# A change to a kernel

A Trainium2 kernel in Tile. Each change is traced through the code before it is run; then its result is given, and at the end why.

## The inputs

From the reference program:

~~~python
D_MODEL = 2048
BATCH = 1
SEQ = 256
DEPTH = 1
GRID_W = 64
MEM_LEN = 256
ATT_HEAD_DIM = 128
ATT_WIDTH = D_MODEL // 2
ATT_HEADS = ATT_WIDTH // ATT_HEAD_DIM
ATT_KV_HEADS = 2
Q_BLOCK = 128
ROPE_THETA = 10000.0
ML_WIDTH = D_MODEL - ATT_WIDTH
ML_HEADS = 4
ML_V_DIM = ML_WIDTH // ML_HEADS
ML_QK_DIM = ML_V_DIM // 2
ML_CHUNK = 64
MIX_WIDTH = ATT_WIDTH + ML_WIDTH
IN_SPLITS = (ATT_WIDTH, ATT_KV_HEADS * ATT_HEAD_DIM, ATT_KV_HEADS * ATT_HEAD_DIM,
             ML_HEADS * ML_QK_DIM, ML_HEADS * ML_QK_DIM, ML_WIDTH, ML_WIDTH,
             2 * ML_HEADS, 2 * ML_HEADS)
IN_TOTAL = sum(IN_SPLITS)
XA_HEADS = 4
XA_HEAD_DIM = D_MODEL // XA_HEADS
PEER_HEADS = 8
PEER_NKEYS = 128
PEER_EXPERTS = PEER_NKEYS * PEER_NKEYS
PEER_TOPK = 16
PEER_QDIM = 256
PEER_BLOCK = 128
ALPHA = (2.0 * DEPTH) ** 0.25
BETA = (8.0 * DEPTH) ** -0.25
LN_EPS = 1e-5
RMS_EPS = 1e-6
kernel_name = "hybrid_attn_mlstm_peer_encoder"
_first_inputs = setup_inputs
~~~

The reference program's inputs, by name, type and shape:

~~~text
x: float32 [1, 256, 2048]
mem: float32 [1, 256, 2048]
w_in: float32 [1, 2048, 4624]
b_igate: float32 [1, 2, 4]
b_fgate: float32 [1, 2, 4]
att_q_norm: float32 [1, 128]
att_k_norm: float32 [1, 128]
ml_norm: float32 [1, 1024]
w_out: float32 [1, 2048, 2048]
ln1_g: float32 [1, 2048]
ln1_b: float32 [1, 2048]
xa_wq: float32 [1, 2048, 2048]
xa_wk: float32 [1, 2048, 2048]
xa_wv: float32 [1, 2048, 2048]
xa_wo: float32 [1, 2048, 2048]
ln2_g: float32 [1, 2048]
ln2_b: float32 [1, 2048]
peer_wq: float32 [1, 2048, 2048]
peer_subkeys: float32 [1, 8, 2, 128, 128]
peer_u: float32 [1, 16384, 2048]
peer_v: float32 [1, 16384, 2048]
ln3_g: float32 [1, 2048]
ln3_b: float32 [1, 2048]
~~~

## The kernel

This version passes the check below. Parts that the changes do not touch are left out, as marked.

~~~python
import math
from collections import deque
from contextlib import ExitStack
import concourse.bass as bass
import concourse.tile as tile
from concourse import mybir
from concourse.masks import make_identity
# ... lines 8 to 13 stand in the diff
P = 128
T = 256
NT = 2
D = 2048
KT = D // P
ALPHA = 2.0 ** 0.25
LN_EPS = 1e-5
RMS_EPS = 1e-6
NEG = -1.0e30
# ... lines 23 to 28 stand in the diff
         dbg=None, nq=NQ):
    nc = tc.nc
    V, S, G, PE = nc.vector, nc.scalar, nc.gpsimd, nc.tensor
    dbg = dbg or {}
    def dump(name, ap):
        if name in dbg:
            nc.sync.dma_start(dbg[name], ap)
    ctx = ExitStack()
    def pool(name, bufs=1, space=None, stack=ctx):
        kw = {"space": space} if space is not None else {}
        return stack.enter_context(tc.tile_pool(name=name, bufs=bufs, **kw))
    PS = bass.MemoryType.PSUM
    cp = pool("const")
# ... lines 42 to 44 left out
    hi_p = pool("hi", 3)
    lo_p = pool("lo", 3)
    ps_tp = pool("ps_tp", 2, PS)
    ps_ms = pool("ps_ms", 2, PS)
    ps_pj = pool("ps_pj", 4, PS)
    dram = pool("dram", 1, bass.MemoryType.DRAM)
    def tp_tile(name):
        return ps_tp.tile([P, 512], F32, name=name, tag="tp")
    def ms_tile(name):
        return ps_ms.tile([P, 512], F32, name=name, tag="ms")
    def pj_tile(name):
        return ps_pj.tile([P, 512], F32, name=name, tag="pj")
    def raw_tile(name):
        return raw_p.tile([P, 2048], F32, name=name, tag="raw")
    S.preload_act_table_set("natural_log_exp_and_others")
    ident = cp.tile([P, P], F32, name="ident")
    make_identity(nc, ident)
    iota = cp.tile([P, P], F32, name="iota")
    G.iota(iota, [[1, P]], channel_multiplier=0, allow_small_or_imprecise_dtypes=True)
    eps_c = cp.tile([P, 2], F32, name="eps_c")
    G.memset(eps_c[:, 0:1], RMS_EPS)
    G.memset(eps_c[:, 1:2], LN_EPS)
    def copy_on(eng, dst, src):
        if eng == 0:
            S.copy(dst, src)
        else:
            V.tensor_copy(dst, src)
    def split(hi, lo, src):
        S.copy(hi, src)
        V.tensor_tensor(lo, src, hi.bitcast(F32), ALU.subtract)
    def rsqrt(dst, src, scale, eps_ap, tmp_pool, n, nm):
        v = tmp_pool.tile([P, n], F32, name=f"rsv_{nm}", tag=f"rsv{n}")
        t = tmp_pool.tile([P, n], F32, name=f"rst_{nm}", tag=f"rst{n}")
        V.tensor_scalar(v, src, scale, eps_ap, ALU.mult, ALU.add)
        S.activation(t, v, AF.Ln)
        S.activation(dst, t, AF.Exp, scale=-0.5)
        V.tensor_tensor(t, dst, dst, ALU.mult)
        V.tensor_tensor(t, t, v, ALU.mult)
        V.tensor_scalar(t, t, -0.5, 1.5, ALU.mult, ALU.add)
        V.tensor_tensor(dst, dst, t, ALU.mult)
    def new_op(p, nm):
        return (p.tile([P, KT, T], F32R, name=nm + "_h", tag="oph"),
                p.tile([P, KT, T], F32R, name=nm + "_l", tag="opl"))
    def op_chunk(op, src, kg, nm, parts=1):
        xs = raw_tile(f"{nm}s{kg}")[:, :1024].rearrange("p (k t) -> p k t", k=4)
        n = 4 // parts
        for i in range(parts):
            k = slice(i * n, i * n + n)
            nc.sync.dma_start(xs[:, k, :], src[kg][:, k, :])
            ko = slice(kg * 4 + i * n, kg * 4 + i * n + n)
            split(op[0][:, ko, :], op[1][:, ko, :], xs[:, k, :])
    def proj_gen(op, w, width, nm, consumer, ps_tile=None, before=None):
        ps = [(ps_tile or pj_tile)(f"{nm}_ps{t}") for t in range(NT)]
        for kg in range(4):
            if before is not None:
                before(kg)
            raw = raw_tile(f"{nm}_r{kg}").rearrange("p (k c) -> p k c", k=4)[:, :, :width]
            if before is not None and kg == 0:
                for k2 in range(4):
                    nc.scalar.dma_start(raw[:, k2, :], w[kg][:, k2, :])
            else:
                nc.sync.dma_start(raw, w[kg])
            for k2 in range(2):
                hi = hi_p.tile([P, 1024], F32R, name=f"{nm}_h{kg}{k2}", tag="hi")
                lo = lo_p.tile([P, 1024], F32R, name=f"{nm}_l{kg}{k2}", tag="lo")
                hv = hi.rearrange("p (k c) -> p k c", k=2)[:, :, :width]
                lv = lo.rearrange("p (k c) -> p k c", k=2)[:, :, :width]
                if before is not None and kg == 0:
                    for kk in range(2):
                        split(hv[:, kk, :], lv[:, kk, :], raw[:, 2 * k2 + kk, :])
                else:
                    split(hv, lv, raw[:, 2 * k2:2 * k2 + 2, :])
                for kk in range(2):
                    k = kg * 4 + k2 * 2 + kk
                    st, sp = k == 0, k == KT - 1
                    for t in range(NT):
                        s = slice(t * P, (t + 1) * P)
                        PE.matmul(ps[t][:, :width], op[0][:, k, s], hv[:, kk, :], start=st, stop=False)
                        PE.matmul(ps[t][:, :width], op[1][:, k, s], hv[:, kk, :], start=False, stop=False)
                    for t in range(NT):
                        s = slice(t * P, (t + 1) * P)
                        PE.matmul(ps[t][:, :width], op[0][:, k, s], lv[:, kk, :], start=False, stop=sp)
            if kg == 3:
                late.append(lambda: consumer(ps))
            yield
    late = deque()
    side = deque()
    def flush():
        while late:
            late.popleft()()
    def step(n, q=side, fl=True):
        if fl:
            flush()
        while n > 0 and q:
            if next(q[0], "end") == "end":
# ... lines 140 to 142 left out
    def proj(*a, n=0, **k):
        g = proj_gen(*a, **k)
        for i, _ in enumerate(g):
            step(n, fl=i < 3)
    def proj_pair(a, b, lead):
        ga, gb = proj_gen(*a), proj_gen(*b)
        for g, n in ((ga, lead), (gb, lead), (ga, 4 - lead), (gb, 4 - lead)):
            for _ in range(n):
                next(g)
                flush()
# ... lines 153 to 163 left out
    hA = acc_p.tile([P, NT, D], F32, name="hA", tag="acc")
# ... lines 165 to 169 left out
    G.memset(mva[:, :, :, 256:257], 1.0)
    def to_hA(c0):
        def f(ps):
            for t in range(NT):
                copy_on(t, hA[:, t, c0:c0 + 512], ps[t])
        return f
    def softmax_rows(sp, p, nblk, scale, nm):
        mx = ap2x.tile([P, nblk], F32, name=f"mx{nm}", tag=f"mx{nblk}")
        ls = ap2x.tile([P, nblk], F32, name=f"ls{nm}", tag=f"ls{nblk}")
        V.tensor_reduce(mx, sp, AX.X, ALU.max)
        V.tensor_scalar(mx, mx, -scale, None, ALU.mult)
        for j in range(nblk):
            S.activation(p[:, j, :], sp[:, j, :], AF.Exp, bias=mx[:, j:j + 1], scale=scale,
                         accum_out=ls[:, j:j + 1])
        V.reciprocal(ls, ls)
        for j in range(nblk):
            V.tensor_scalar(p[:, j, :], p[:, j, :], ls[:, j:j + 1], None, ALU.mult)
    ap2x = ap2
    def rope(parts, heads, nm):
        nh_ = len(heads)
        ss = ap_.tile([P, NT, nh_], F32, name=f"ss{nm}")
        for tt in range(NT):
            for i, h in enumerate(heads):
                scr = ap2.tile([P, 256], F32, name=f"sq{nm}{tt}{h}", tag="sq")
                S.activation(scr[:, :P], hA[:, tt, h * P:(h + 1) * P], AF.Square,
                             accum_out=ss[:, tt, i:i + 1])
            yield
        rs = ap_.tile([P, NT, nh_], F32, name=f"rs{nm}")
        rsqrt(rs.rearrange("p a b -> p (a b)"), ss.rearrange("p a b -> p (a b)"),
              1.0 / P, eps_c[:, 0:1], ap_, NT * nh_, nm)
        for tt in range(NT):
            i0 = 0
            for h0, nh, w_ in parts:
                qv = hA[:, tt, h0 * P:(h0 + nh) * P].rearrange("p (h f) -> p h f", h=nh)
                V.tensor_tensor(qv, qv, rs[:, tt, i0:i0 + nh].unsqueeze(2).to_broadcast([P, nh, P]), ALU.mult)
# ... lines 205 to 209 left out
                for g_ in range(2):
                    for hf in range(2):
                        G.tensor_tensor(t6[:, :, g_, hf, :], q6[:, :, g_, 1 - hf, :],
                                        s6[:, g_, hf, :].unsqueeze(1).to_broadcast([P, nh, 32]), ALU.mult)
                V.tensor_tensor(t1, qv, tabc[:, w_, tt].unsqueeze(1).to_broadcast([P, nh, P]), ALU.mult)
                V.tensor_tensor(qv, t1, t2, ALU.add)
                i0 += nh
                yield
    kT = ap_.tile([P, 2, T], F32, name="kT")
    def gqa(hps):
        def heads_T(dst, h0, nm):
            tp = tp_tile(nm)
# ... lines 222 to 230 left out
        for hp in hps:
# ... lines 232 to 236 left out
            for tt in range(NT):
                sp = ms_tile(f"gsp{hp}{tt}")
# ... lines 239 to 261 left out
    def mgates():
# ... lines 263 to 266 left out
        rows = raw_tile("gate_rows")
        li, lf, b = (rows[:4, i * 512:(i + 1) * 512].rearrange("p (a b) -> p a b", a=2) for i in range(3))
        zz = rows[:4, 1536:1536 + T]
        for dst, c0 in ((li, 0), (lf, 8)):
# ... lines 271 to 305 left out
        G.affine_select(msk[:, 0, :], msk[:, 0, :], pattern=[[1, P]], compare_op=ALU.is_ge, fill=NEG,
                        base=0, channel_multiplier=-1)
        G.affine_select(msk[:, 1, :], msk[:, 1, :], pattern=[[-1, P]], compare_op=ALU.is_ge, fill=NEG,
                        base=0, channel_multiplier=1)
# ... lines 310 to 313 left out
    def mlstm(h):
# ... lines 315 to 322 left out
        for st in range(2):
# ... lines 324 to 329 left out
        for d in range(2):
            bc = tp_tile(f"mbc{h}{d}")
            PE.matmul(bc[:, :T], sel[:, h, :], nM[:, d, :], start=True, stop=True)
            dd = ap2.tile([P, 3, P], F32, name=f"mD{h}{d}", tag="mD")
# ... lines 334 to 364 left out
    def mlstm_out():
        hm, mss = ml["hm"], ml["mss"]
        rs = ap_.tile([P, NT, 4], F32, name="mrs")
# ... lines 368 to 374 left out
        for kp in range(4):
# ... lines 376 to 380 left out
            sl = slice(8 + kp * 2, 10 + kp * 2)
# ... lines 382 to 385 left out
        S.activation(tmp, tmp, AF.Exp, scale=-1.0)
        S.activation(tmp, tmp, AF.Ln, bias=1.0)
# ... lines 388 to 400 left out
    def c_g(ps):
        for t in range(NT):
            V.tensor_copy(gt[:, t, :], ps[t][:, 248:264])
        side.append(mgates())
        for t in range(NT):
            sig(t, slice(776, 1024), ps[t][:, 0:248])
    def c_mo(c0, w):
        def f(ps):
            for t in range(NT):
                sig(t, slice(c0, c0 + w), ps[t][:, :w])
        return f
    def small_loads():
        nc.scalar.dma_start(mlrow[:, :1024], ml_norm.to_broadcast([P, 1024]))
        nc.scalar.dma_start(lnc, lncol)
        csr = raw_tile("csr")
# ... lines 416 to 419 left out
        nc.scalar.dma_start(grow[:, 0, :], att_q_norm.to_broadcast([P, P]))
        nc.scalar.dma_start(grow[:, 1, :], att_k_norm.to_broadcast([P, P]))
        nc.scalar.dma_start(bgate[:, 0:8], b_igate.rearrange("o a b -> o (a b)").to_broadcast([P, 8]))
        nc.scalar.dma_start(bgate[:, 8:16], b_fgate.rearrange("o a b -> o (a b)").to_broadcast([P, 8]))
        for w_ in range(2):
            V.tensor_tensor(tabc[:, w_], cs[:, 0], grow[:, w_].unsqueeze(1).to_broadcast([P, NT, P]), ALU.mult)
            for hf in range(2):
                dst = tabs[:, w_].rearrange("p n (g h f) -> p n g h f", g=2, h=2)
                sn = cs[:, 1].rearrange("p n (g h f) -> p n g h f", g=2, h=2)
                gr = grow[:, w_].rearrange("p (g h f) -> p g h f", g=2, h=2)
                for n in range(NT):
                    V.tensor_tensor(dst[:, n, :, hf, :], sn[:, n, :, hf, :], gr[:, :, 1 - hf, :], ALU.mult)
# ... lines 432 to 438 left out
    late.append(lambda: side.extend([rope(((8, 2, 1), (0, 4, 0)), (8, 9, 0, 1, 2, 3), "a"), gqa((0, 1))]))
    proj(xop, w_inA[1], 512, "p1", to_hA(512), n=3)
    late.append(lambda: side.extend([rope(((4, 4, 0),), (4, 5, 6, 7), "b"), gqa((2, 3))]))
# ... lines 442 to 444 left out
    late.append(lambda: side.extend([mlstm(0), mlstm(1)]))
    proj(xop, w_inA[6], 512, "p6", c_mv(2), n=4)
    late.append(lambda: side.extend([mlstm(2), mlstm(3)]))
# ... lines 448 to 458 left out
    res = acc_p.tile([P, NT, D], F32, name="res1", tag="acc")
    for tt in range(NT):
        nc.sync.dma_start(res[:, tt, :], x[0, tt * P:(tt + 1) * P, :])
    def add_res(bn, blk):
        def f(ps):
            c = slice(blk * 512, (blk + 1) * 512)
            for t in range(NT):
                V.scalar_tensor_tensor(res[:, t, c], res[:, t, c], ALPHA, ps[t], ALU.mult, ALU.add)
                V.bn_stats(bn[:, t, blk, :], res[:, t, c])
        return f
    def ln_stats(bn, nm, pl):
        mv = pl.tile([P, NT, 2], F32, name=f"mv{nm}", tag="lnmv")
        rs = pl.tile([P, NT], F32, name=f"lrs{nm}", tag="lnrs")
        nb = pl.tile([P, NT], F32, name=f"lnb{nm}", tag="lnnb")
        for t in range(NT):
            V.bn_aggr(mv[:, t, :], bn[:, t])
        rsqrt(rs, mv[:, :, 1], 1.0, eps_c[:, 1:2], pl, NT, f"ln{nm}")
        V.scalar_tensor_tensor(nb, mv[:, :, 0], -1.0, rs, ALU.mult, ALU.mult)
        return rs, nb, mv
    def ln_to_op(op, bn, li_, nm, pl, pl2):
        rs, nb, mv = ln_stats(bn, nm, pl)
        for blk in range(4):
            c = slice(blk * 512, (blk + 1) * 512)
            S.activation(res[:, 0, c], res[:, 0, c], AF.Identity, bias=nb[:, 0:1], scale=rs[:, 0:1])
            V.tensor_scalar(res[:, 1, c], res[:, 1, c], rs[:, 1:2], nb[:, 1:2], ALU.mult, ALU.add)
            for kp in range(2):
                tp = tp_tile(f"{nm}tp{blk}{kp}")
                tm = pl2.tile([P, 2, T], F32, name=f"{nm}tm{blk}{kp}", tag="lntm")
                k0 = blk * 4 + kp * 2
                for j in range(2):
                    for tt in range(NT):
                        PE.transpose(tp[:, j * T + tt * P:j * T + (tt + 1) * P],
                                     res[:, tt, (k0 + j) * P:(k0 + j + 1) * P], ident)
                for j in range(2):
                    V.tensor_scalar(tm[:, j, :], tp[:, j * T:(j + 1) * T],
                                    lnc[:, 2 * li_, k0 + j:k0 + j + 1], lnc[:, 2 * li_ + 1, k0 + j:k0 + j + 1],
                                    ALU.mult, ALU.add)
                hv, lv = op[0][:, k0:k0 + 2, :], op[1][:, k0:k0 + 2, :]
                S.copy(hv, tm)
                V.tensor_tensor(lv, tm, hv.bitcast(F32), ALU.subtract)
    def ln_res(g_row, b_row, nm):
        gr = raw_tile(f"{nm}g")
        br = raw_tile(f"{nm}b")
        nc.sync.dma_start(gr, g_row.to_broadcast([P, D]))
        nc.sync.dma_start(br, b_row.to_broadcast([P, D]))
        for t in range(NT):
            G.tensor_tensor(res[:, t, :], res[:, t, :], gr, ALU.mult)
            G.tensor_tensor(res[:, t, :], res[:, t, :], br, ALU.add)
# ... lines 507 to 511 left out
    flush()
# ... lines 513 to 518 left out
    cv = cr_.tile([P, NT, D], F32, name="cv")
    def block_T(dst, ps, nm):
        kb = cr2.tile([P, NT, 512], F32, name=f"kb{nm}", tag="kb")
        for t in range(NT):
            copy_on(t, kb[:, t, :], ps[t])
        for kp in range(2):
            tp = tp_tile(f"{nm}btp{kp}")
            for j in range(2):
                for tt in range(NT):
                    PE.transpose(tp[:, j * T + tt * P:j * T + (tt + 1) * P],
# ... lines 529 to 540 left out
    flush()
    ln_res(ln1_g, ln1_b, "l1r")
    oop = new_op(opA_p, "oT")
    def cross_head(h):
        def f(ps):
            qT = cr2.tile([P, 4, T], F32, name=f"cqT{h}", tag="cqT")
            block_T(qT, ps, f"q{h}")
            sp = ms_tile(f"csp{h}")
            for tt in range(NT):
                for k in range(4):
                    PE.matmul(sp[:, tt * T:(tt + 1) * T], qT[:, k, tt * P:(tt + 1) * P], ckT[:, h * 4 + k, :],
                              start=k == 0, stop=k == 3)
            p = cr2.tile([P, 2, T], F32, name=f"cp{h}", tag="cp")
            softmax_rows(sp.rearrange("p (a b) -> p a b", a=2), p, 2, 512 ** -0.5, f"c{h}")
            tp = tp_tile(f"cpt{h}")
            for sc in range(2):
                for tt in range(NT):
                    PE.transpose(tp[:, sc * T + tt * P:sc * T + (tt + 1) * P],
                                 p[:, tt, sc * P:(sc + 1) * P], ident)
            pT = cr2.tile([P, 2, T], F32, name=f"cpT{h}", tag="cpT")
            S.copy(pT.rearrange("p a b -> p (a b)"), tp)
            for kp in range(2):
                o = ms_tile(f"co{h}{kp}")
                for j in range(2):
                    c0 = h * 512 + (kp * 2 + j) * P
                    for sc in range(2):
                        PE.matmul(o[:, j * T:(j + 1) * T], cv[:, sc, c0:c0 + P], pT[:, sc, :],
                                  start=sc == 0, stop=sc == 1)
                sl = slice(h * 4 + kp * 2, h * 4 + kp * 2 + 2)
                split(oop[0][:, sl, :], oop[1][:, sl, :], o.rearrange("p (a b) -> p a b", a=2))
# ... lines 571 to 573 left out
    flush()
# ... lines 575 to 577 left out
    proj(*wx[2])
    proj(*wx[3])
    flush()
    x2op = new_op(opB_p, "x2T")
    ln_to_op(x2op, bn2, 1, "l2", cr_, cr2)
    dump("x2_h", x2op[0].bitcast(F32))
    dump("x2_l", x2op[1].bitcast(F32))
    st2.close()
    st1.close()
    stU = ExitStack()
    ghp = pool("gh", min(LEAD, nq), None, stU)
    sm_ = pool("small", 1, None, stU)
    gd = dram.tile([P, 16, P, 16], F32, name="gate_dram")
# ... lines 591 to 597 stand in the diff
    slT = ta.tile([P, 3, T], F32, name="slT")
    tvs = [ta.tile([P, 16, 16], F32, name=f"tv{t}") for t in range(NT)]
    tis = [ta.tile([P, 16, 16], U32, name=f"ti{t}") for t in range(NT)]
    def top16(vals, idx, src, scratch):
        V.max(vals[:, 0:8], src)
        V.max_index(idx[:, 0:8], vals[:, 0:8], src)
        V.match_replace(scratch, vals[:, 0:8], src, -3.0e38)
        V.max(vals[:, 8:16], scratch)
        V.max_index(idx[:, 8:16], vals[:, 8:16], scratch)
    def topk1(blk, tt, sS):
        for j in range(4):
            scr = ta2.tile([P, P], F32, name=f"scr{blk}{tt}{j}", tag="scr")
            top16(tvs[tt][:, blk * 4 + j, :], tis[tt][:, blk * 4 + j, :], sS[:, j, :], scr)
            if j % 2:
                yield
    def c_pq(blk):
        def f(ps):
            qbT = raw_tile(f"pqb{blk}")
# ... lines 616 to 619 left out
            for kp in range(2):
                tp = tp_tile(f"pqtp{blk}{kp}")
                for j in range(2):
                    for tt in range(NT):
                        PE.transpose(tp[:, j * T + tt * P:j * T + (tt + 1) * P],
                                     qb[:, tt, (kp * 2 + j) * P:(kp * 2 + j + 1) * P], ident)
                copy_on(0, qT[:, kp * 2:kp * 2 + 2, :], tp.rearrange("p (a b) -> p a b", a=2))
            for tt in range(NT):
                sp = ms_tile(f"pss{blk}{tt}")
                for j in range(4):
                    PE.matmul(sp[:, j * P:(j + 1) * P], qT[:, j, tt * P:(tt + 1) * P], skT[:, blk * 4 + j, :],
                              start=True, stop=True)
                sS = ta2.tile([P, 4, P], F32, name=f"psS{blk}{tt}", tag="psS")
                S.copy(sS.rearrange("p a b -> p (a b)"), sp)
                side.append(topk1(blk, tt, sS))
        return f
# ... lines 636 to 642 stand in the diff
                S.activation(g[:, t, :], h[t], AF.Gelu)
# ... lines 644 to 650 stand in the diff
        V.tensor_copy(tf, tis[tt])
        tvv = tvs[tt].rearrange("p (h c) a -> p h c a", c=2)
        tff = tf.rearrange("p (h c) a -> p h c a", c=2)
        for hp in range(4):
            pos = ta2.tile([P, 2, 16], U32, name=f"pos{tt}{hp}", tag="pos")
            for j in range(2):
                h = hp * 2 + j
                cand = ta2.tile([P, 16, 16], F32, name=f"cand{tt}{h}", tag="cand")
                V.tensor_tensor(cand, tvv[:, h, 0, :].unsqueeze(2).to_broadcast([P, 16, 16]),
                                tvv[:, h, 1, :].unsqueeze(1).to_broadcast([P, 16, 16]), ALU.add)
                scr = ta2.tile([P, 256], F32, name=f"scc{tt}{h}", tag="scc")
                top16(bS[:, h, :], pos[:, j, :], cand.rearrange("p a b -> p (a b)"), scr)
                yield
            ab = ta2.tile([P, 2, 2, 16], U32, name=f"ab{tt}{hp}", tag="ab")
# ... lines 665 to 668 left out
            for c, dst in ((0, iF), (1, jF)):
                eq = ta2.tile([P, 32, 16], F32, name=f"eq{tt}{hp}{c}", tag="eq", bufs=1)
                V.tensor_tensor(eq, abf[:, c].rearrange("p h k -> p (h k)").unsqueeze(2).to_broadcast([P, 32, 16]),
                                iota[:, :16].unsqueeze(1).to_broadcast([P, 32, 16]), ALU.is_equal)
                for j in range(2):
                    ev = eq[:, j * 16:(j + 1) * 16, :]
                    G.tensor_tensor(ev, ev, tff[:, hp * 2 + j, c, :].unsqueeze(1).to_broadcast([P, 16, 16]),
                                    ALU.mult)
                V.tensor_reduce(dst[:, hp * 2:hp * 2 + 2, :].rearrange("p h k -> p (h k)"), eq, AX.X, ALU.add)
            yield
        mxs = ta2.tile([P, HEADS], F32, name=f"mxs{tt}", tag="mxs")
        V.tensor_copy(mxs, bS[:, :, 0])
        V.tensor_tensor(bS, bS, mxs.unsqueeze(2).to_broadcast([P, HEADS, 16]), ALU.subtract)
        S.activation(bS, bS, AF.Exp)
        V.tensor_reduce(mxs, bS, AX.X, ALU.add)
        V.reciprocal(mxs, mxs)
        V.tensor_tensor(bS, bS, mxs.unsqueeze(2).to_broadcast([P, HEADS, 16]), ALU.mult)
        tp = tp_tile(f"sltp{tt}")
        for i, src in enumerate((iF, jF, bS)):
            PE.transpose(tp[:, i * P:(i + 1) * P], src.rearrange("p h k -> p (h k)"), ident)
        V.tensor_copy(slT[:, :, tt * P:(tt + 1) * P], tp[:, :3 * P].rearrange("p (a b) -> p a b", a=3))
        yield
    def gates(tt):
        pend = deque()
        def finish():
            tch, t4, stg, ohs = pend.popleft()
            gp = (tp_tile if t4 % 2 else ms_tile)(f"gp{tch}_{t4}")
            for t1, (ohj, ohi) in enumerate(ohs):
                PE.matmul(gp[:, t1 * P:(t1 + 1) * P], ohj, ohi, start=True, stop=True)
            S.copy(stg[:, :, t4 * 4:(t4 + 1) * 4].rearrange("p i t -> p t i"),
                   gp.rearrange("p (t i) -> p t i", t=4))
            if t4 == 3:
                nc.sync.dma_start(gd[:, tch], stg)
        for tch in range(tt * 8, tt * 8 + 8):
            stg = stgp.tile([P, P, 16], F32, name=f"stg{tch}", tag="stg")
            for t4 in range(4):
                ohs = []
                for t1 in range(4):
                    t = tch * 16 + t4 * 4 + t1
                    ohj = toh.tile([P, P], F32, name=f"ohj{t}", tag="ohj")
                    ohi = toh.tile([P, P], F32, name=f"ohi{t}", tag="ohi")
                    V.tensor_scalar(ohj, iota, slT[:, 1, t:t + 1], slT[:, 2, t:t + 1], ALU.is_equal, ALU.mult)
                    if t1 % 2:
                        S.activation(ohi, iota, AF.Abs, bias=slT[:, 0, t:t + 1], scale=-1.0)
                        S.activation(ohi, ohi, AF.Relu, bias=1.0, scale=-1.0)
                    else:
                        V.tensor_scalar(ohi, iota, slT[:, 0, t:t + 1], None, ALU.is_equal)
                    ohs.append((ohj, ohi))
                pend.append((tch, t4, stg, ohs))
                if len(pend) > 1:
                    finish()
# ... lines 720 to 725 stand in the diff
    def lead_step(n, k):
        step(n)
        if not side and late_gates[0] < NT:
            side2.append(gates(late_gates[0]))
            late_gates[0] += 1
            if late_gates[0] < NT:
                side.append(topk2(late_gates[0]))
        step(k, side2)
# ... lines 734 to 846 stand in the diff
            r = res[:, t, c]
            if blk > 1 - t:
                V.scalar_tensor_tensor(r, r, mv[:, 0:1], gr[:, c], ALU.subtract, ALU.mult)
                V.scalar_tensor_tensor(r, r, rs, br[:, c], ALU.mult, ALU.add)
            else:
                S.activation(r, r, AF.Identity, bias=nb, scale=rs)
# ... lines 853 to 876 stand in the diff
_OUTS = [((1, 256, 2048), 'float32')]
def _rope_tables():
    import numpy as np
    t = np.arange(256)
    inv = (np.float32(10000.0) ** (-np.arange(32, dtype=np.float32) / np.float32(32))).astype(np.float32)
    ang_r = (t // 64).astype(np.float32)[:, None] * inv
    ang_c = (t % 64).astype(np.float32)[:, None] * inv
    cos = np.concatenate([np.cos(ang_r), np.cos(ang_r), np.cos(ang_c), np.cos(ang_c)], 1)
    sin = np.concatenate([-np.sin(ang_r), np.sin(ang_r), -np.sin(ang_c), np.sin(ang_c)], 1)
    return cos.astype(np.float32), sin.astype(np.float32)
def _layout(inputs):
    import numpy as np
# ... lines 889 to 907 left out
    r["peer_uT"] = a["peer_u"][0].reshape(NQ, 512, 4, 4, P).transpose(0, 2, 4, 3, 1)
    r["peer_v"] = a["peer_v"][0].reshape(NQ, 2, 2, P, 2, 1024).transpose(0, 4, 1, 3, 2, 5)
    for n in ("ln3_g", "ln3_b"):
# ... lines 911 to 913 left out
def kernel(**inputs):
# ... lines 915 to 921 left out
    for name, a in _layout(inputs).items():
        arrays[f"in_{name}_dram"] = a
        args.append(nc.dram_tensor(f"in_{name}_dram", a.shape, _mybir.dt.from_np(a.dtype), kind="ExternalInput").ap())
    for i, (shape, dtype) in enumerate(_OUTS):
        dt = _mybir.dt.from_np(_np.dtype(dtype))
        args.append(nc.dram_tensor(f"out_{i}_dram", shape, dt, kind="ExternalOutput").ap())
# ... lines 928 to 930 left out
    got = tuple(r.results[0][f"out_{i}_dram"] for i in range(len(_OUTS)))
    return got[0]
~~~

## The check

Each version is built for the chip and then run in the instruction-level simulator with its race detector on. The run must end, and the outputs must be finite and agree with the reference within bounds. A version can fail by a data race, a semaphore race, a deadlock, NaN or inf, wrong values, a read of memory that it has not written, or a refusal by the build. The simulator fills memory that was never written with NaN and refuses most reads of bytes that still belong to an earlier tile. Tile gives a tile its slot at its first write; tiles of one tag take their slots in the order in which the code first writes them, while other ready work may be reordered; a deadlock over slots is found when the kernel is built.

## Change 1, to the kernel above

~~~diff
--- before.py
+++ after.py
@@ -8,6 +8,8 @@
 F32 = mybir.dt.float32
 F32R = mybir.dt.float32r
 U32 = mybir.dt.uint32
+I32 = mybir.dt.int32
+BF16 = mybir.dt.bfloat16
 AF = mybir.ActivationFunctionType
 ALU = mybir.AluOpType
 AX = mybir.AxisListType
@@ -23,6 +25,14 @@
 HEADS = 8
 NQ = 32
 LEAD = 11
+VPACE = 4.6
+VFROM = 13
+ROW = 258
+FAR = 65536.0
+CAPS = (53, 32, 32)
+BASE = (0, CAPS[0], CAPS[0] + CAPS[1])
+PLACES = sum(CAPS) * P
+STAGES = ((40, (13, 7, 7)), (72, (25, 14, 14)), (96, (34, 19, 19)), (112, (40, 23, 23)), (128, CAPS))
 def body(tc, x, xT, memT, w_inA, w_inB, b_igate, b_fgate, att_q_norm, att_k_norm, ml_norm, w_out,
          ln1_g, ln1_b, xa_wq, xa_wk, xa_wv, xa_wo, ln2_g, ln2_b, lncol,
          peer_wq, subkeysT, peer_uT, peer_v, ln3_g, ln3_b, cos_t, sin_t, out,
@@ -591,7 +601,7 @@
     stA = ExitStack()
     ta = pool("topA", 1, None, stA)
     ta2 = pool("topA2", 2, None, stA)
-    toh = pool("toh", 10, None, stA)
+    toh = pool("toh", 8, None, stA)
     stgp = pool("stg", 2, None, stA)
     skT = raw_tile("skT").rearrange("p (h k) -> p h k", h=16)
     nc.sync.dma_start(skT, subkeysT)
@@ -636,7 +646,7 @@
     for blk in range(4):
         proj(x2op, peer_wq[blk], 512, f"pq{blk}", c_pq(blk), n=1)
     ghs = {}
-    def Ugen(q):
+    def Ugen(q, early=True):
         def done(h):
             g = ghp.tile([P, NT, 512], F32, name=f"gh{q}", tag="gh")
             for t in range(NT):
@@ -644,7 +654,7 @@
             ghs[q] = g
             if q == nq - 1:
                 tc.keep_in_program_order(S.preload_act_table_set("natural_log_exp_and_others"))
-        return proj_gen(x2op, peer_uT[q], 512, f"u{q}", done, ps_tile=pj_tile if q < LEAD else ms_tile)
+        return proj_gen(x2op, peer_uT[q], 512, f"u{q}", done, ps_tile=pj_tile if early else ms_tile)
     def topk2(tt):
         iF, jF, bS = (ta2.tile([P, HEADS, 16], F32, name=f"{n}{tt}", tag=n) for n in ("iF", "jF", "bS"))
         tf = ta2.tile([P, 16, 16], F32, name=f"tf{tt}", tag="tf", bufs=1)
@@ -720,6 +730,36 @@
                 yield
         while pend:
             finish()
+    before_m = sm_.tile([P, P], BF16, name="before_m")
+    ones_m = sm_.tile([P, P], BF16, name="ones_m")
+    G.memset(ones_m, 1.0)
+    tri = raw_tile("tri")[:, :P]
+    G.memset(tri, 1.0)
+    G.affine_select(tri, tri, pattern=[[1, P]], compare_op=ALU.is_gt, fill=0.0, base=0, channel_multiplier=-1)
+    V.tensor_copy(before_m, tri)
+    zero8 = sm_.tile([P, 8], F32, name="zero8")
+    G.memset(zero8, 0.0)
+    run0 = sm_.tile([P, 3], F32, name="run0")
+    need = sm_.tile([P, len(STAGES), 3], F32, name="need")
+    chk = sm_.tile([P, len(STAGES), 3], F32, name="chk")
+    for k in range(3):
+        G.memset(run0[:, k:k + 1], BASE[k] * P - FAR)
+        for n, (_, tiles) in enumerate(STAGES):
+            G.memset(need[:, n, k:k + 1], (BASE[k] + tiles[k]) * P - FAR)
+    vat = sm_.tile([P, 4 * NQ, ROW - T], I32, name="vat")
+    G.iota(vat.rearrange("p (q ip ii) w -> p q ip ii w", ip=2, ii=2),
+           [[1024, NQ], [256, 2], [1, 2], [512, 2]], base=0, channel_multiplier=2)
+    idx = sm_.tile([P, 4 * NQ], U32, name="idx")
+    table = dram.tile([PLACES, ROW], F32, name="table")
+    dense = [dram.tile([P, 4, T], F32, name=f"dense{q}") for q in range(NQ)]
+    res_d = dram.tile([P, NT, D], F32, name="res_d")
+    zr = raw_tile("zr")[:, :ROW]
+    G.memset(zr, 0.0)
+    def zero_list(k):
+        lo, hi = STAGES[-2][1][k], CAPS[k]
+        r0 = (BASE[k] + lo) * P
+        nc.sync.dma_start(table[r0:r0 + (hi - lo) * P, :].rearrange("(p r) w -> p r w", p=P),
+                          zr.unsqueeze(1).to_broadcast([P, hi - lo, ROW]))
     side2 = deque()
     late.append(lambda: side.append(topk2(0)))
     late_gates = [0]
@@ -734,113 +774,152 @@
     for q in range(min(LEAD, nq)):
         if q == min(LEAD, nq) - 2:
             ln_res(ln2_g, ln2_b, "l2r")
+        if 2 <= q < 5:
+            zero_list(q - 2)
         for i, _ in enumerate(Ugen(q)):
             lead_step(1, 2 if q < 5 else 4)
     while side or side2:
         lead_step(1, 2)
     dump("slT", slT)
     stA.close()
+    nc.sync.dma_start(res_d, res)
     stV = ExitStack()
-    gp_ = pool("gate", 2, None, stV)
-    aop = pool("aop", 2, None, stV)
-    atp = pool("at", 2, None, stV)
+    rowp = pool("rows", 2, None, stV)
+    arp = pool("ar", 3, None, stV)
+    ahp = pool("ah", 3, None, stV)
+    vp = pool("vrows", 5, None, stV)
+    rtp = pool("route", 2, None, stV)
     Gt = {}
-    am = {}
+    run = [run0]
+    scat = []
+    covered = [0]
+    sync_data = mybir.DependencyInfo(mybir.DependencyClass.Sync, mybir.DependencyReason.DATA)
+    def route(g):
+        gg = raw_tile(f"G{g}").rearrange("p (c i t) -> p c i t", c=16, i=8)
+        nc.sync.dma_start(gg, gd[:, :, g * 8:g * 8 + 8, :])
+        Gt[g] = gg
+        cnt = rtp.tile([P, NT, 8], F32, name=f"cnt{g}", tag="cnt")
+        V.tensor_reduce(cnt, gg.rearrange("p (n c) i t -> p n i c t", n=NT), AX.XY, ALU.max)
+        V.tensor_scalar(cnt, cnt, 0.0, None, ALU.is_gt)
+        M = rtp.tile([P, 3, 8], BF16, name=f"M{g}", tag="M")
+        V.tensor_tensor(M[:, 0], cnt[:, 0], cnt[:, 1], ALU.mult)
+        V.tensor_tensor(M[:, 1:3], cnt, M[:, 0].unsqueeze(1).to_broadcast([P, NT, 8]), ALU.subtract)
+        pp = tp_tile(f"pp{g}")
+        Mf = M.rearrange("p k i -> p (k i)")
+        PE.matmul(pp[:, 0:24], before_m, Mf, start=True, stop=True)
+        PE.matmul(pp[:, 24:48], ones_m, Mf, start=True, stop=True)
+        inc = rtp.tile([P, 3, 8], F32, name=f"inc{g}", tag="inc")
+        for k in range(3):
+            V.tensor_tensor_scan(inc[:, k], pp[:, 24 + 8 * k:32 + 8 * k], zero8, run[0][:, k:k + 1], ALU.add, ALU.add)
+        end = rtp.tile([P, 3], F32, name=f"end{g}", tag="end")
+        V.tensor_copy(end, inc[:, :, 7])
+        run[0] = end
+        for n, (rows, _) in enumerate(STAGES):
+            if rows == 8 * g + 8:
+                V.tensor_copy(chk[:, n], inc[:, :, 7])
+        V.tensor_tensor(inc.rearrange("p k i -> p (k i)"), inc.rearrange("p k i -> p (k i)"), pp[:, 24:48], ALU.subtract)
+        V.tensor_tensor(inc.rearrange("p k i -> p (k i)"), inc.rearrange("p k i -> p (k i)"), pp[:, 0:24], ALU.add)
+        V.tensor_tensor(inc, inc, M, ALU.mult)
+        pf = rtp.tile([P, 8], F32, name=f"pf{g}", tag="pf")
+        V.tensor_reduce(pf, inc.rearrange("p k i -> p i k"), AX.X, ALU.add)
+        V.tensor_scalar(idx[:, g * 8:g * 8 + 8], pf, FAR, None, ALU.add)
     def Agen(q):
         if q % 2 == 0:
-            gg = gp_.tile([P, 16, 8, 16], F32, name=f"G{q}", tag="G")
-            nc.sync.dma_start(gg, gd[:, :, q * 4:q * 4 + 8, :])
-            Gt[0] = gg
-        gg = Gt[0]
-        ah = aop.tile([P, 4, T], F32R, name=f"ah{q}", tag="ah")
-        al = aop.tile([P, 4, T], F32R, name=f"al{q}", tag="al")
+            route(q // 2)
+        gg = Gt[q // 2]
+        r = rowp.tile([P, 4, ROW], F32, name=f"row{q}", tag="row")
+        V.tensor_copy(r[:, :, T:ROW].bitcast(I32), vat[:, 4 * q:4 * q + 4, :])
         for b in range(2):
             tp = tp_tile(f"ta{q}_{b}")
             for a in range(2):
                 for t in range(NT):
                     PE.transpose(tp[:, a * T + t * P:a * T + (t + 1) * P],
                                  ghs[q][:, t, (2 * b + a) * P:(2 * b + a + 1) * P], ident)
-            at = atp.tile([P, 2, T], F32, name=f"at{q}_{b}", tag="at")
-            i0 = (q % 2) * 4 + 2 * b
             for a in range(2):
-                V.tensor_tensor(at[:, a, :].rearrange("p (c t) -> p c t", c=16),
+                V.tensor_tensor(r[:, 2 * b + a, :T].rearrange("p (c t) -> p c t", c=16),
                                 tp[:, a * T:(a + 1) * T].rearrange("p (c t) -> p c t", c=16),
-                                gg[:, :, i0 + a, :], ALU.mult)
-            sl = slice(2 * b, 2 * b + 2)
-            S.copy(ah[:, sl, :], at)
-            V.tensor_tensor(al[:, sl, :], at, ah[:, sl, :].bitcast(F32), ALU.subtract)
-        am[q] = (ah, al)
+                                gg[:, :, (q % 2) * 4 + 2 * b + a, :], ALU.mult)
+            yield
         ghs.pop(q)
-    def Vhalf(q, half):
-        free = q >= nq - LEAD and half == 1
-        o = [[(ms_tile if free and t == 0 else pj_tile)(f"o{t}{c}_{q}{half}") for c in range(2)] for t in range(NT)]
-        ah, al = am[q]
-        for ip in range(2):
-            v = raw_tile(f"v{q}_{half}_{ip}").rearrange("p (i d) -> p i d", i=2)
-            nc.sync.dma_start(v, peer_v[q, half, ip])
-            for ii in range(2):
-                a = ip * 2 + ii
-                vh = hi_p.tile([P, 1024], F32R, name=f"vh{q}{half}{a}", tag="hi")
-                vl = lo_p.tile([P, 1024], F32R, name=f"vl{q}{half}{a}", tag="lo")
-                S.copy(vh, v[:, ii, :])
-                V.tensor_tensor(vl, v[:, ii, :], vh.bitcast(F32), ALU.subtract)
-                st, sp = a == 0, a == 3
-                for t in range(NT):
-                    s = slice(t * P, (t + 1) * P)
-                    for c in range(2):
-                        dd = slice(c * 512, (c + 1) * 512)
-                        PE.matmul(o[t][c], ah[:, a, s], vh[:, dd], start=st, stop=False)
-                        PE.matmul(o[t][c], al[:, a, s], vh[:, dd], start=False, stop=False)
-                for t in range(NT):
-                    s = slice(t * P, (t + 1) * P)
-                    for c in range(2):
-                        dd = slice(c * 512, (c + 1) * 512)
-                        PE.matmul(o[t][c], ah[:, a, s], vl[:, dd], start=False, stop=sp)
-        for t in range(NT):
-            for c in range(2):
-                dd = slice(half * 1024 + c * 512, half * 1024 + (c + 1) * 512)
-                if q == 0:
-                    V.scalar_tensor_tensor(res[:, t, dd], res[:, t, dd], ALPHA, o[t][c], ALU.mult, ALU.add)
-                else:
-                    V.tensor_tensor(res[:, t, dd], res[:, t, dd], o[t][c], ALU.add)
-                if q == nq - 1:
-                    V.bn_stats(bn3[:, t, half * 2 + c, :], res[:, t, dd])
-    def Vlast(q):
-        ah, al = am[q]
-        o = [[(ms_tile if t == 0 else pj_tile)(f"o{t}{c}_last") for c in range(2)] for t in range(NT)]
-        spare = gp_.tile([P, 2, 1024], F32R, name="vspare", tag="G")
-        hl = []
-        for ip in range(2):
-            v = raw_tile(f"v{q}_1_{ip}").rearrange("p (i d) -> p i d", i=2)
-            nc.sync.dma_start(v, peer_v[q, 1, ip])
-            for ii in range(2):
-                if not hl:
-                    vh, vl = spare[:, 0, :], spare[:, 1, :]
-                else:
-                    vh = hi_p.tile([P, 1024], F32R, name=f"vhl{ip}{ii}", tag="hi")
-                    vl = lo_p.tile([P, 1024], F32R, name=f"vll{ip}{ii}", tag="lo")
-                split(vh, vl, v[:, ii, :])
-                hl.append((vh, vl))
-        order = [(a, c) for a in range(2) for c in range(2)] + [(a, c) for c in range(2) for a in (2, 3)]
-        for t in range(NT):
-            s = slice(t * P, (t + 1) * P)
-            for a, c in order:
-                vh, vl = hl[a]
-                dd = slice(c * 512, (c + 1) * 512)
-                for i, (l, r) in enumerate(((ah, vh), (al, vh), (ah, vl))):
-                    tc.keep_in_program_order(PE.matmul(o[t][c], l[:, a, s], r[:, dd], start=a == 0 and i == 0,
-                                                       stop=a == 3 and i == 2))
-            for c in range(2):
-                dd = slice(1024 + c * 512, 1024 + (c + 1) * 512)
-                V.tensor_tensor(res[:, t, dd], res[:, t, dd], o[t][c], ALU.add)
-                V.bn_stats(bn3[:, t, 2 + c, :], res[:, t, dd])
-            ln_out(t)
-    def ln_out(t):
-        mv = sm_.tile([P, 2], F32, name=f"mvo{t}")
-        rs = sm_.tile([P, 1], F32, name=f"rso{t}")
-        nb = sm_.tile([P, 1], F32, name=f"nbo{t}")
+        nc.sync.dma_start(dense[q], r[:, :, :T])
+        for a in range(4):
+            i = 4 * q + a
+            ins = G.indirect_dma_start(out=table, out_offset=bass.IndirectOffsetOnAxis(ap=idx[:, i:i + 1], axis=0),
+                                       in_=r[:, a, :], in_offset=None, bounds_check=PLACES - 1, oob_is_err=False)
+            tc.declare_no_dep(ins.ins, group="table", reason="places of their own")
+            tc.add_to_no_dep_group("table", ins.ins)
+            scat.append(ins.ins)
+        yield
+    bn3 = sm_.tile([P, NT, 4, 6], F32, name="bn3")
+    v_rows = peer_v.rearrange("q h a p b d -> (q h a p b) d")
+    def Vstage(n, lo, hi):
+        order = []
+        for k in range(3):
+            m = hi[k] - lo[k]
+            for s in range(lo[k], hi[k], 2):
+                w = min(2, hi[k] - s)
+                at = (s - lo[k] + 0.5 * w) / m
+                order.append((0.8 * at if k == 1 else 0.2 + 0.8 * at if k == 2 else 0.05 + 0.9 * at, k, s, w))
+        order.sort()
+        first, last = {}, {}
+        for x, (_, k, s, w) in enumerate(order):
+            for t in ((0, 1) if k == 0 else (k - 1,)):
+                first.setdefault(t, (k, s))
+                last[t] = (k, s + w - 1)
+        fin = n == len(STAGES) - 1
+        for half in range(2):
+            o = [[pj_tile(f"o{n}{half}{t}{c}") for c in range(2)] for t in range(NT)]
+            for _, k, s0, w in order:
+                nm = f"{n}{half}{k}{s0}"
+                ar = arp.tile([P, 2, ROW], F32, name=f"ar{nm}", tag="ar")[:, :w]
+                r0 = (BASE[k] + s0) * P
+                ins = nc.sync.dma_start(ar, table[r0:r0 + w * P, :].rearrange("(g p) w -> p g w", p=P))
+                for x in scat[covered[0]:]:
+                    tc.add_manual_dep(ins.ins, x.name, sync_data, reason="rows of the table")
+                covered[0] = len(scat)
+                tc.add_to_no_dep_group("table", ins.ins)
+                c0, cw = ((0, T), (0, P), (P, P))[k]
+                ah = ahp.tile([P, 2, T], F32R, name=f"ah{nm}", tag="ah")
+                al = ahp.tile([P, 2, T], F32R, name=f"al{nm}", tag="al")
+                split(ah[:, :w, :cw], al[:, :w, :cw], ar[:, :, c0:c0 + cw])
+                for a in range(w):
+                    v = vp.tile([P, 1024], F32, name=f"v{nm}{a}", tag="v")
+                    G.indirect_dma_start(out=v, out_offset=None, in_=v_rows,
+                                         in_offset=bass.IndirectOffsetOnAxis(
+                                             ap=ar[:, a, T + half:T + half + 1].bitcast(U32), axis=0),
+                                         bounds_check=4 * NQ * 2 * P - 1, oob_is_err=False)
+                    vh = hi_p.tile([P, 1024], F32R, name=f"vh{nm}{a}", tag="hi")
+                    vl = lo_p.tile([P, 1024], F32R, name=f"vl{nm}{a}", tag="lo")
+                    split(vh, vl, v)
+                    ts = (0, 1) if k == 0 else (k - 1,)
+                    for i, (l, r) in enumerate(((ah, vh), (al, vh), (ah, vl))):
+                        for t in ts:
+                            l_ = l[:, a, t * P:(t + 1) * P] if k == 0 else l[:, a, :P]
+                            for c in range(2):
+                                PE.matmul(o[t][c], l_, r[:, c * 512:(c + 1) * 512],
+                                          start=first[t] == (k, s0 + a) and i == 0,
+                                          stop=last[t] == (k, s0 + a) and i == 2)
+                    for t in ts:
+                        if last[t] == (k, s0 + a):
+                            add_out(t, half, o[t], n == 0, fin)
+                            if fin and half == 1:
+                                ln_out(t)
+                    yield 1.38 * len(ts)
+    def add_out(t, half, o, first, stats):
+        for c in range(2):
+            dd = slice(half * 1024 + c * 512, half * 1024 + (c + 1) * 512)
+            if first:
+                V.scalar_tensor_tensor(res[:, t, dd], res[:, t, dd], ALPHA, o[c], ALU.mult, ALU.add)
+            else:
+                V.tensor_tensor(res[:, t, dd], res[:, t, dd], o[c], ALU.add)
+            if stats:
+                V.bn_stats(bn3[:, t, half * 2 + c, :], res[:, t, dd])
+    def ln_out(t, nm=""):
+        mv = sm_.tile([P, 2], F32, name=f"mvo{nm}{t}")
+        rs = sm_.tile([P, 1], F32, name=f"rso{nm}{t}")
+        nb = sm_.tile([P, 1], F32, name=f"nbo{nm}{t}")
         V.bn_aggr(mv, bn3[:, t])
-        rsqrt(rs, mv[:, 1:2], 1.0, eps_c[:, 1:2], sm_, 1, f"o{t}")
+        rsqrt(rs, mv[:, 1:2], 1.0, eps_c[:, 1:2], sm_, 1, f"o{nm}{t}")
         V.scalar_tensor_tensor(nb, mv[:, 0:1], -1.0, rs, ALU.mult, ALU.mult)
         for blk in range(4):
             c = slice(blk * 512, (blk + 1) * 512)
@@ -853,24 +932,85 @@
                 G.tensor_tensor(r, r, gr[:, c], ALU.mult)
                 G.tensor_tensor(r, r, br[:, c], ALU.add)
             nc.sync.dma_start(out[0, t * P:(t + 1) * P, c], r)
-    bn3 = sm_.tile([P, NT, 4, 6], F32, name="bn3")
-    for q in range(nq):
-        ug = Ugen(q + LEAD) if q + LEAD < nq else iter(())
-        if q == 0:
-            Agen(q)
-        for half in range(2):
-            if half == 1 and q + 1 < nq:
-                Agen(q + 1)
-            if q == nq - 1 and half == 1:
-                gr, br = raw_tile("l3g"), raw_tile("l3b")
-                nc.sync.dma_start(gr, ln3_g.to_broadcast([P, D]))
-                nc.sync.dma_start(br, ln3_b.to_broadcast([P, D]))
-                Vlast(q)
+    done_u, done_a, st_n = [LEAD], [0], [0]
+    cur_a, cur_v = [None], [None]
+    credit = [0.0]
+    def a_step(n):
+        while n > 0:
+            if cur_a[0] is None:
+                if done_a[0] >= min(done_u[0], nq):
+                    return
+                cur_a[0] = Agen(done_a[0])
+            if next(cur_a[0], "end") == "end":
+                cur_a[0] = None
+                done_a[0] += 1
             else:
-                Vhalf(q, half)
-            next(ug, None)
-            next(ug, None)
-        flush()
+                n -= 1
+    def v_step(us):
+        credit[0] = min(credit[0] + us, 12.0)
+        while credit[0] > 0:
+            if cur_v[0] is None:
+                if st_n[0] == len(STAGES) or 4 * done_a[0] < STAGES[st_n[0]][0]:
+                    return
+                lo = STAGES[st_n[0] - 1][1] if st_n[0] else (0, 0, 0)
+                cur_v[0] = Vstage(st_n[0], lo, STAGES[st_n[0]][1])
+                st_n[0] += 1
+            got = next(cur_v[0], None)
+            if got is None:
+                cur_v[0] = None
+            else:
+                credit[0] -= got
+    for q in range(LEAD, nq):
+        for i, _ in enumerate(Ugen(q, q < VFROM)):
+            flush()
+            a_step(3)
+            if q >= VFROM:
+                v_step(VPACE)
+        done_u[0] = q
+    flush()
+    done_u[0] = nq
+    gr, br = raw_tile("l3g"), raw_tile("l3b")
+    nc.sync.dma_start(gr, ln3_g.to_broadcast([P, D]))
+    nc.sync.dma_start(br, ln3_b.to_broadcast([P, D]))
+    while done_a[0] < nq:
+        a_step(3)
+        v_step(4.0)
+    e = len(STAGES) - 1
+    V.tensor_tensor(chk[:, :e], chk[:, :e], need[:, :e], ALU.is_lt)
+    V.tensor_tensor(chk[:, e], chk[:, e], need[:, e], ALU.is_gt)
+    over = sm_.tile([P, 1], F32, name="over")
+    V.tensor_reduce(over, chk, AX.XY, ALU.max)
+    flag = sm_.tile([P, 1], I32, name="flag")
+    V.tensor_copy(flag, over)
+    while cur_v[0] is not None or st_n[0] < len(STAGES):
+        v_step(12.0)
+    more = nc.values_load(flag[0:1, 0:1], min_val=0, max_val=1)
+    with tc.If(more > 0):
+        for t in range(NT):
+            nc.sync.dma_start(res[:, t, :], res_d[:, t, :])
+        for q in range(nq):
+            r = rowp.tile([P, 4, ROW], F32, name=f"rowx{q}", tag="row")
+            nc.sync.dma_start(r[:, :, :T], dense[q])
+            ah = hi_p.tile([P, 4, T], F32R, name=f"ahx{q}", tag="hi")
+            al = lo_p.tile([P, 4, T], F32R, name=f"alx{q}", tag="lo")
+            split(ah, al, r[:, :, :T])
+            for half in range(2):
+                o = [[pj_tile(f"x{q}{half}{t}{c}") for c in range(2)] for t in range(NT)]
+                for a in range(4):
+                    v = vp.tile([P, 1024], F32, name=f"vx{q}{half}{a}", tag="v")
+                    nc.sync.dma_start(v, peer_v[q, half, a // 2][:, a % 2, :])
+                    vh = hi_p.tile([P, 1024], F32R, name=f"vhx{q}{half}{a}", tag="hi")
+                    vl = lo_p.tile([P, 1024], F32R, name=f"vlx{q}{half}{a}", tag="lo")
+                    split(vh, vl, v)
+                    for i, (l, rr) in enumerate(((ah, vh), (al, vh), (ah, vl))):
+                        for t in range(NT):
+                            for c in range(2):
+                                PE.matmul(o[t][c], l[:, a, t * P:(t + 1) * P], rr[:, c * 512:(c + 1) * 512],
+                                          start=a == 0 and i == 0, stop=a == 3 and i == 2)
+                for t in range(NT):
+                    add_out(t, half, o[t], q == 0, q == nq - 1)
+        for t in range(NT):
+            ln_out(t, "x")
     stV.close()
     stU.close()
     ctx.close()
~~~

### Trace

1. The diff in order.
 - Constants: ROW=258, FAR=65536, CAPS (53,32,32), PLACES=14976, STAGES; I32 and BF16.
 - `toh` goes from 10 to 8 slots. `Ugen` picks `pj_tile` or `ms_tile` by `early`.
 - New `sm_` tiles: `before_m`, `ones_m`, `zero8`, `run0`, `need`, `chk`, `vat`, `idx`. New DRAM tiles: `table`, `dense`, `res_d`. Raw tiles `tri` and `zr`; `zero_list`.
 - After `stA`: `res_d` store, pools rows/ar/ah/vrows/route, `route`, new `Agen`, `Vstage`, `add_out`, renamed `ln_out`.
 - The tail: `a_step`, `v_step`, overflow flag, `values_load`, a `tc.If` fallback.

2. `before_m`: `pattern=[[1, P]]`, `channel_multiplier=-1`, `is_gt` keeps j-p>0, so row p column j is 1 for p<j. As the stationary operand it gives sum over p<j, an exclusive prefix. `ones_m` gives the total in every partition. The entries are 0/1 in bf16 with fp32 PSUM, so counts are exact. Both matmuls use `start=True` on disjoint columns 0:24 and 24:48 of one bank; the Trainium skill's PSUM page says `first_mm` clears bits, not data, so the first result survives.

3. `route(0)`: `gd[:, :, 0:8, :]` is [P,16,8,16], 2048 floats, exactly one raw tile. The view `(n c) i t -> p n i c t` splits chunks 0-7 (first 128 tokens) from 8-15. Reduction over c,t leaves [P,2,8]; it has four free dims. M[0] is both, M[1:3] only one. The scan starts at BASE*P-FAR and adds totals; subtracting the own total and adding the prefix gives exclusive place minus FAR. Multiplying by M and adding FAR gives the place, or 65536 where nothing is chosen, above bounds 14975 and dropped. All magnitudes are below 2^24. Each DVE op here has at most one PSUM input: the scan takes pp and `zero8`, the later ops `inc` and pp. Legal.

4. `vat` against `v_rows`: flattened (q h a p b) has strides 1024, 512, 256, 2, 1. The iota gives 1024q+256ip+ii+512w+2p. Match; maximum 32767 equals `bounds_check`. The int copy is exact, and DMA moves the bits untouched. In `Vstage` the column T+half is read as U32. Zero-filled rows give index 0 and zero coefficients, hence a finite zero product.

5. Are table rows read before being written? Stage 0 reads tiles 0:13, 0:7, 0:7 after 40 of 128 key rows. If picks are about uniform, 16384 per block over 16384 experts, a hit is about 0.63: both 0.40, one only 0.23. At 5120 experts that is about 16, 9.3 and 9.3 tiles against 13, 7, 7. At 112 rows: about 44.7, 26, 26 against 40, 23, 23. Total: 51.1, 29.8, 29.8 against 53, 32, 32. Final-stage gaps are covered by `zero_list`: it writes tiles 40:53, 23:32, 23:32, the last stage's span exactly. Actual counts depend on the data; they cannot be formed from the code. The fallback repairs values but an unwritten row read earlier would still be NaN, so this remains a residual risk.

6. Order of zero-fill, scatter and read. `zero_list` DMAs stay outside group "table", so Tile still orders scatters and reads after them. The scatters are exempt among themselves and hit distinct places, since the place is a prefix count. A read takes `add_manual_dep` on `scat[covered[0]:]`. Only the first read of a stage waits; do later ones slip ahead? All `ar` tiles share a tag, so their first writes keep code order, and all issue on `nc.sync`, after that queue's wait. The needed scatters are listed, because a stage starts only if `4 * done_a >= rows` and done_a advances after the generator ends. Later scatters are exempt against earlier reads; they land at places beyond the count already passed, which `need` checks. Distinct bytes.

7. Slots. G tile in raw: in steady state at q=14 `Agen(12)` calls `route(6)`; `Agen(13)` runs at q=15 after four more U raws. Does G6 block them? `skT` was already held across sixteen raws of the `pq` projections, and Tile allocates from a free pool, so U raws reuse other slots. At the end `gr`, `br` and G15 need three raw slots together; `raw_p`'s count is in omitted lines. The removed `Vlast` held gr and br beside its v tiles, so at least three is plausible.

8. `gh` has 11 slots: gh11 needs gh0 released; at q=11 the first three chunks' a_steps emit Agen 0-2 before the consumer writes. At q=12 Agen 4-7; at q=13 Agen 8-11 with done_u=12. From then one per q: q=31 emits Agen 29, and the tail 30 and 31. gh[q-11] is always consumed earlier. `done_u[0]=q` lags one, so no missing `ghs` key.

9. PSUM: 2+2+4=8 banks. U uses pj for q<13 and v_step starts at q=13, where U takes ms; Vstage holds four pj. Transposes and `pp` use tp. So the `pj` waits stay backward, including q=13's first V tile after u12's consumer flushed.

10. Accumulation: for k=0 both t get matmuls; `first[t]`/`last[t]` follow the sorted order. Stage 0's smallest key is k=1's, so start for t=0 falls on (1,0), i=0; the stop is on the final tile. Each o[t][c] fills its own bank, so no other group's bits are cleared. Lists 1 and 2 take columns 0:128 and 128:256, matching M[1], M[2]. ALPHA is applied at n==0 in both halves once; bn_stats only in the last stage, then `ln_out(t)` after half 1. `gr`, `br` are bound before stage 4 can start (needs done_a=32).

11. Flag: `chk[:, n]` is written for rows 40,72,96,112,128, that is g=4,8,11,13,15, all reached. Every partition holds the same total. The fallback reloads `res`, its `hi` tile holds one of three slots, and `dense` is written for all q. Its shapes agree: [P,4,256] is 1024 elements.

12. Space: `stV` now is 8256+6192+12288+20480 bytes plus about 1 KiB of route tiles, near 48 KiB, against 36 KiB before; small adds about 2 KiB, matched by `toh` giving back 2×2×512=2048 bytes. The `topA` pools closed first. The total cannot be formed.

13. Weighing: no certain fault appears. The riskiest access is the staged read of `table` beside exempt scatters; it closes on `tc.add_manual_dep(ins.ins, x.name, sync_data, ...)` and the prefix places, with data-dependent counts as the remaining doubt. A pass is forecast; an unwritten-row read or a race report would be the alternatives.

Verdict before the run: it passes the check (chance of passing: 69 in 100).

### Result

The version passed the check. It also gave the right result on a Trainium2 chip.

## Why change 1 passed

A near version deadlocked:

~~~text
DeadlockException: Deadlock detected!
Tile u14_r3_11414 (needed by I-11415, InstDMACopy from kernel.py::115) is waiting for a slot of tag 'raw' of pool 'raw' (bufs=5); all of that tag's slots are held by G6_11168, u13_r3_11012, u14_r0_11134, u14_r1_11260, u14_r2_11340.
Tile row15_12278 (needed by I-12279, InstTensorCopy from kernel.py::830) is waiting for a slot of tag 'row' of pool 'rows' (bufs=2); all of that tag's slots are held by row13_11535, row14_11902.
Tile o0010_10884 (needed by I-10936, InstMatmult from kernel.py::898) is waiting for a slot of tag 'pj' of pool 'ps_pj' (bufs=4); all of that tag's slots are held by o0000_10882, o0001_10883, u13_ps0_10644, u13_ps1_10645.
[cut]
~~~

From that version to this one:

~~~diff
--- before.py
+++ after.py
@@ -27,4 +27,5 @@
 LEAD = 11
 VPACE = 4.6
+VFROM = 13
 ROW = 258
 FAR = 65536.0
@@ -961,8 +962,9 @@
                 credit[0] -= got
     for q in range(LEAD, nq):
-        for i, _ in enumerate(Ugen(q, cur_v[0] is None and st_n[0] == 0)):
+        for i, _ in enumerate(Ugen(q, q < VFROM)):
             flush()
             a_step(3)
-            v_step(VPACE)
+            if q >= VFROM:
+                v_step(VPACE)
         done_u[0] = q
     flush()
~~~

The easiest place to break was the four-slot `pj` tag, shared by the U projections and `Vstage`. By the code's own counts, `a_step(3)` brings `done_a` to 10 in the third chunk of q=13, and `4 * done_a` = 40 opens stage 0. `Ugen(q, q < VFROM)` has already put u13's accumulators in `ms_tile`. u12's were read by its consumer in q=12's last chunk, so all four `pj` slots can go to `o`.

The near version chose by `cur_v[0] is None and st_n[0] == 0`, tested once, before u13 began. That was still true, so u13 took `pj` and the stage opened in the middle of it. The message shows the outcome: `o0010` waits while `o0000`, `o0001`, `u13_ps0`, `u13_ps1` hold all four slots.

The rest of the cycle is likely, since the message is cut. The stage's credit of 12 writes six `vh` tiles before u13's last chunk, and the last four feed `o0010`. With three `hi` slots, first written in code order, u13's final `hi` tiles stand behind them, so u13's accumulators never finish. The stuck `raw` and `row` tiles follow from that.

The deciding rule is slot order within a tag, from the check's statement and the message. The near version gave no program for a chip.

The trace in hindsight. Step 9 decided it: "U uses pj for q<13 and v_step starts at q=13, where U takes ms". It did not follow the `hi` slots, and step 13 ranked the table read as the riskiest access instead.

Step 6 is false at "Only the first read of a stage waits". `scat[covered[0]:]` is scanned at every read, and `a_step` adds scatters between chunks, so later reads of one stage also receive dependencies.

Step 1 is false at "renamed `ln_out`": the function keeps its name and gains an `nm` argument. Step 7 guessed the `raw` count, which stands in left-out lines; the message gives `bufs=5`. Step 5's doubt about rows not yet written is settled for the test's input only. Whether the `tc.If` fallback ran is not shown. Step 12's total stayed unformed; the build accepted it. No second fault was named.

To carry over. When two interleaved generators share a PSUM tag, find the chunk at which the second one starts and check which pool the first chose before that chunk. Then follow the other shared tags, here `hi`, whose code order can keep the first from finishing.
